# A change to a kernel

A Trainium2 kernel in raw Bass for eight cores. Each change is traced through the code before it is run; then its result is given, and at the end why.

## The inputs

From the reference program:

~~~python
D_MODEL = 1024
BATCH = 1
SEQ = 1024
DEPTH = 1
CHUNK = 64
D_MIX = D_MODEL
D_CONV = D_MIX // 2
CONV_WIDTH = 3
N_HEADS = 8
HEAD_DIM = (D_MIX - D_CONV) // N_HEADS
D_ATTN = N_HEADS * HEAD_DIM
ROT_DIM = HEAD_DIM // 4
ROPE_THETA = 500000.0
IDX_HEADS = 4
IDX_DIM = 64
IDX_ROT_DIM = IDX_DIM // 4
INDEX_TOPK = 256
Q_BLOCK = 128
EPS = 1e-6
SPLIT_SIZES = (
    D_CONV, D_CONV, D_CONV, D_CONV,
    D_ATTN, D_ATTN, D_ATTN, D_ATTN,
    IDX_HEADS * IDX_DIM, IDX_DIM, IDX_HEADS,
)
PROJ_DIM = sum(SPLIT_SIZES)
kernel_name = "hybrid_shortconv_dsa_sandwich"
_drawn_inputs = setup_inputs
def setup_inputs(seed: int = 0) -> dict:
    key = jax.random.key(seed)
    ks = jax.random.split(key, 7)
    x = jax.random.normal(ks[0], (BATCH, SEQ, D_MODEL), jnp.float32)
    norm_pre_g = 1.0 + 0.05 * jax.random.normal(ks[1], (DEPTH, D_MODEL), jnp.float32)
    w_in = jax.random.normal(ks[2], (DEPTH, D_MODEL, PROJ_DIM), jnp.float32) * (D_MODEL ** -0.5)
    conv_w = jax.random.normal(ks[3], (DEPTH, CONV_WIDTH, D_CONV), jnp.float32) * (CONV_WIDTH ** -0.5)
    w_out = jax.random.normal(ks[4], (DEPTH, D_MIX, D_MODEL), jnp.float32) * (D_MIX ** -0.5)
    norm_post_g = 1.0 + 0.05 * jax.random.normal(ks[5], (DEPTH, D_MODEL), jnp.float32)
    return {"x": x, "norm_pre_g": norm_pre_g, "w_in": w_in, "conv_w": conv_w,
            "w_out": w_out, "norm_post_g": norm_post_g}
def setup_inputs(seed=0):
    import zlib
    import numpy as np
    out = dict(_drawn_inputs(seed))
    spreads = {}
    factors = {}
    for name, (base, spread) in spreads.items():
        noise = np.random.default_rng([zlib.crc32(name.encode()), seed]).standard_normal(out[name].shape)
        drawn = base * np.exp(spread * noise) if base else spread * noise
        out[name] = __import__('jax').numpy.asarray(drawn.astype(out[name].dtype))
    for name, factor in factors.items():
        out[name] = (out[name] * factor).astype(out[name].dtype)
    return out
~~~

## The kernel

This version passes the check below. Parts that the changes do not touch are left out, as marked.

~~~python
from contextlib import ExitStack
import numpy as np
import concourse.bass as bass
from concourse import mybir
F32 = mybir.dt.float32
F32R = mybir.dt.float32r
BF16 = mybir.dt.bfloat16
F16 = mybir.dt.float16
I32 = mybir.dt.int32
I16 = mybir.dt.int16
U16 = mybir.dt.uint16
ALU = mybir.AluOpType
ACT = mybir.ActivationFunctionType
CORES = 8
BLOCK_OF_CORE = (0, 3, 4, 7, 1, 2, 5, 6)
P = 128
SEQ, DM = 1024, 1024
TILES = SEQ // P
KB = DM // P
HALF = 512
CHUNK = 64
TOPK = 256
HEADS, HD = 8, 64
IH = 4
ROT = 16
RH = ROT // 2
DC = 512
CB = DC // P
TAPS = 3
HALO = TAPS - 1
OWN = P + HALO
IQC = IH * HD + IH
PAIRS = HEADS // 2
BIG = 3.0e38
REFUSE = -3.3895314e38
EPS = 1e-6
SCALE = HD ** -0.5
IDX_SCALE = (HD ** -0.5) * (IH ** -0.5)
BITS = 16
RANK0 = 2.0 * TOPK
OVER = 4.0 * SEQ
WARM_UP = 9
K_UNITS = (0, 1, 2, 6)
Q_BLOCK, H_BLOCK, C_BLOCK, ZA_BLOCK, ZC_BLOCK, B_BLOCK = range(6)
BLOCK_COL = {"q": 4 * DC, "h": 0, "c": 2 * DC, "zc": 3 * DC, "b": DC, "za": 7 * DC}
Q_UNITS = (3, 4, 5, 7)
V_UNITS = tuple(range(8, 12))
OWN_UNITS = {0: Q_UNITS, **{b: tuple(range(8 + 4 * b, 12 + 4 * b)) for b in range(1, 6)}}
OUT_UNITS = tuple(range(32, 40))
CONV_UNITS = OWN_UNITS[H_BLOCK] + OWN_UNITS[C_BLOCK]
PLAIN_UNITS = (OWN_UNITS[ZC_BLOCK][2], OWN_UNITS[ZC_BLOCK][3])
WHOLE_UNITS = CONV_UNITS + PLAIN_UNITS
RING = 5
PLACES = (0, 1, 2, 3, 4, 0, 1, 3, 2, 4, 0, 3)
FIRST_TAIL = CONV_UNITS[-1] + 1
CONV_PLACES = (1, 2, 4, 0)
TAIL_PLACES = (6, 3, 1, 2, 4, 0, 5)
FIRST = 2 * P
def parts(*widths):
    at = [sum(widths[:n]) for n in range(len(widths) + 1)]
    return [slice(a, b) for a, b in zip(at, at[1:])]
GAIN_A, X_A, KI_A, W_A = parts(KB, HALF, HD, FIRST)
X_B, KI_B, W_B = parts(HALF, 3 * HD, FIRST)
KI_PARTS = (slice(0, 1), slice(1, 4), slice(4, 8))
def steps(text):
    names = [(word.rstrip(".0123456789"), word) for word in text.split()]
    return [(name, *(int(n) for n in word[len(name):].split(".") if n)) for name, word in names]
SP_STEPS = steps("""w20 w14 w15 w16 w17 w18 w19 w21 w22 w23 w24 w25 w26 w27 w28 w29 w30 w31 w32 w33 w34 w35 w36 w37 xr w38 w39""")
PE_STEPS = steps("""W1.0 W1.1 W1.2 W1.3 W2.0 W2.1 W2.2 W2.3 S0 W3.0 W3.1 S1 T0 W3.2 W3.3 T1 O0 W4.0 W4.1 S2 T2 O1 W4.2 W4.3 T3 O2
W5.0 W5.1 S3 W5.2 T4 W5.3 O3 T5 Y O4 F0 F1 T6 O5 F2 T7 F3 O6 F4 O7 F5 G0 G1""")
ACT_STEPS = steps("""h21 h22 h23 h24 e0 e1 h25 t0 e2 ta e3 t1 g0 g1 o0 h28 t2 o1 e4 g2 h29 e5 tc t3 g3 o2 h30 h31 h32 h33 e6 g4 g5
t4 e7 o3 h34 t5 h35 o4 g6 h36 t6 h37 o5 g7 h38 t7 h39 o6 o7""")
DVE_STEPS = steps("""u m0 m1 m2 p0 m3 r0 r1 ga p1 o0 r2 m4 p2 r3 o1 m5 gz p3 r4 o2 r5 m6 m7 p4 gb o3 r6 yq p5 o4 p6 r7 o5 p7 o6 o7""")
POOL_UNITS = tuple(n for n in range(20, 40) if n not in PLAIN_UNITS)
CONV_AFTER = 25
TASKS = {3: ["P"], 7: ["R4", "R5"], 8: ["R6", "R7"], 10: ["B"], 17: ["Q", "V0"], 18: ["V1"], 19: ["V2"], 21: ["V3"],
         24: ["V4"], 27: ["V5"], 28: ["H20"], 30: ["V6"], 31: ["V7"]}
V_BANK = (2, 5, 6, 0, 1, 3, 4, 7)
IDX_BANKS = (2, 5, 6)
K_BANK = (3, 5, 0, 3)
CONV_BANK = {H_BLOCK: 0, C_BLOCK: 4}
LOGITS = [(h, n) for h in range(IH) for n in range(2)]
def build(nc, t_in, out):
    ctx = ExitStack()
    base = [(nc.sbuf_base + 63) // 64 * 64]
    size = {F32: 4, F32R: 4, BF16: 2, F16: 2, I32: 4}
    def place(name, shape, dt, at=None):
        n = (size[dt] * int(np.prod(shape[1:])) + 31) // 32 * 32
        off = base[0] if at is None else at
        if at is None:
            base[0] += n
        assert off + n <= nc.sbuf_usable_end, (name, off, n, nc.sbuf_usable_end)
        return nc.alloc_sbuf_tensor_at(name, shape, dt, offset=off), off, off + n
    def sem(name):
        return ctx.enter_context(nc.semaphore(name))
    with ctx:
        xh, X, _ = place("xh", [P, KB, SEQ], F32R)
        xl, o_xl, x_end = place("xl", [P, KB, SEQ], F32R)
        xraw, _, _ = place("xraw", [P, KB, SEQ], F32, o_xl)
        KH, o_KH, _ = place("KH", [P, PAIRS, SEQ], F32R)
        KL, o_KL, _ = place("KL", [P, PAIRS, SEQ], F32R)
        rotG, _, _ = place("rotG", [P, SEQ], F32, o_KH + (PAIRS - 1) * 4 * SEQ)
        rotX, _, _ = place("rotX", [P, SEQ], F32, o_KH + (PAIRS - 2) * 4 * SEQ)
        Kf, _, _ = place("Kf", [P, PAIRS, SEQ], F32, o_KL)
        rows = [place(f"rows{t}", [P, DM], F32, (o_KH if t < 4 else o_KL) + 4 * DM * (t % 4))[0] for t in range(TILES)]
        VP, o_V, _ = place("VP", [P, TILES, HEADS, 2, HD], F32R)
        wlo, o_wlo, _ = place("wlo", [P, RING, 2 * HALF], F32R)
        wraw, _, _ = place("wraw", [P, RING, 2 * HALF], F32, o_wlo)
        whi, o_whi, _ = place("whi", [P, RING, 2 * HALF], F32R)
        whi_raw, _, _ = place("whi_raw", [P, RING, 2 * HALF], F32, o_whi)
        ident, _, _ = place("ident", [P, P], F32)
        ones, _, _ = place("ones", [P, P], F32)
        rbc, o_rbc, _ = place("rbc", [P, SEQ], F32)
        bias, _, o_high = place("bias", [P, SEQ], BF16, o_rbc)
        mE, _, _ = place("mE", [P, SEQ], BF16, o_rbc)
        mC, _, _ = place("mC", [P, SEQ], F16, o_high)
        junk_low, _, _ = place("junk_low", [P, SEQ], BF16, o_high)
        xo, o_xo, _ = place("xo", [P, 2, KB, P], F32R)
        xoh, xol = xo[:, 0, :, :], xo[:, 1, :, :]
        xg, _, _ = place("xg", [P, KB, OWN], F32)
        rotC, o_rot, _ = place("rotC", [P, SEQ], F32)
        rotS, _, _ = place("rotS", [P, SEQ], F32)
        QTh, _, _ = place("QTh", [P, PAIRS, P], F32R)
        QTl, _, _ = place("QTl", [P, PAIRS, P], F32R)
        key, o_key, _ = place("key", [P, SEQ], F32)
        kd, o_kd, _ = place("kd", [P, SEQ], F32)
        junk_high, _, _ = place("junk_high", [P, SEQ], BF16, o_kd)
        first_a, _, e = place("first_a", [P, W_A.stop], F32, o_key)
        first_b, _, e = place("first_b", [P, W_B.stop], F32, e)
        assert e <= o_kd + 4 * SEQ
        gain = first_a[:, GAIN_A]
        kt, _, _ = place("kt", [P, SEQ], I32, o_kd)
        adm2, _, _ = place("adm2", [P, SEQ], F32, o_kd)
        more = ((o_key, o_kd), (o_rot, o_rot + 4 * SEQ))
        more_raw = [place(f"more_raw{a}", [P, 2 * HALF], F32, o)[0] for a, (o, _) in enumerate(more)]
        more_lo = [place(f"more_lo{a}", [P, 2 * HALF], F32R, o)[0] for a, (o, _) in enumerate(more)]
        more_hi = [place(f"more_hi{a}", [P, 2 * HALF], F32R, o)[0] for a, (_, o) in enumerate(more)]
        def small(name, n):
            return place(name, [P, n], F32)[0]
        gp = small("gp", KB)
        taps, _, _ = place("taps", [P, CB, TAPS], F32)
        r2_diag, r2b = small("r2_diag", OWN), small("r2b", OWN)
        cosq, sinq = small("cosq", RH), small("sinq", RH)
        stdT, rstd = small("stdT", TILES), small("rstd", TILES)
        ssT = small("ssT", TILES)
        own = rstd[:, TILES - 1:TILES]
        half_rstd, half_rstd2, halo_rstd2 = small("half_rstd", 1), small("half_rstd2", 1), small("halo_rstd2", 1)
        eps, zero = small("eps", 1), small("zero", 1)
        wI = small("wI", IH)
        cnt, below, ge, cm, cand = (small(n, 1) for n in ("cnt", "below", "ge", "cm", "cand"))
        need, minus = small("need", 1), small("minus", 1)
        nmax, rsum, rinv = small("nmax", HEADS), small("rsum", HEADS), small("rinv", HEADS)
        sso, stdo, rstdo = small("sso", 4), small("stdo", 1), small("rstdo", 1)
        r1, r2 = small("r1", HEADS * RH), small("r2", HEADS * RH)
        wi2, _, e = place("wi2", [P, KB, P], F32R, o_V)
        kiraw, _, e = place("kiraw", [P, 4, HD], F32, e)
        iqh, o_iqh, e = place("iqh", [P, KB, IQC], F32R, e)
        iql, o_iql, e = place("iql", [P, KB, IQC], F32R, e)
        iqraw, _, _ = place("iqraw", [P, KB, IQC], F32, o_iql)
        kk, o_kk, e = place("kk", [P, SEQ], F32, e)
        assert e <= o_V + (TILES - 1) * 2 * 4 * DC
        kc, _, _ = place("kc", [P, SEQ], F32, o_kd)
        kiH, _, e = place("kiH", [P, SEQ], F32R, o_V)
        adm, _, e = place("adm", [P, SEQ], F32, e)
        qiH, _, e = place("qiH", [P, IH, P], F32R, e)
        qiL, o_qiL, e = place("qiL", [P, IH, P], F32R, e)
        iq, _, e = place("iq", [P, (IH + 1) * HD], F32, e)
        last_v = o_V + (TILES - 1) * 2 * 4 * DC
        assert e <= o_kk
        ks, _, _ = place("ks", [P, SEQ], F32, last_v)
        qs, _, _ = place("qs", [P, DC], F32, last_v)
        Pr, o_Pr, e = place("Pr", [P, 3, SEQ], F32, X)
        PT, o_PT, e = place("PT", [P, 2, TILES, 2, P], F32R, e)
        hT, _, e = place("hT", [P, CB, OWN], F32, e)
        u, _, e = place("u", [P, CB, OWN], F32, e)
        cv, _, e = place("cv", [P, CB, P], F32, e)
        cv1, _, e = place("cv1", [P, CB, P], F32, e)
        cv2, _, e = place("cv2", [P, CB, P], F32, e)
        tz, _, e = place("tz", [P, DC], F32, e)
        gz, _, e = place("gz", [P, DC], F32, e)
        ga, _, e = place("ga", [P, DC], F32, e)
        yf, _, e = place("yf", [P, PAIRS, P], F32, e)
        other, _, e = place("other", [P, 3, P], F32, e)
        yTh, _, e = place("yTh", [P, KB, P], F32R, e)
        yTl, _, e = place("yTl", [P, KB, P], F32R, e)
        assert e <= x_end
        over, _, _ = place("over", [P, SEQ], F32, o_Pr + 4 * SEQ)
# ... lines 188 to 191 left out
        banks = ctx.enter_context(nc.psum_tensor("banks", [P, 8, HALF], F32))
        pb = [banks[:, b, :] for b in range(8)]
        names = """gp_loaded ki_tables_loaded rope_loaded tables_loaded xg_loaded xo_loaded adm_loaded adm2_loaded taps_loaded xr_loaded gP_loaded
            wi_first ki_swapped stored consts_ready ident_ready x_hi x_lo wi_hi wi_lo iqw_hi iqw_lo
            w_hi w_lo v_w_hi xg_ready row_squares first_hi first_lo std_ready rstd_ready
# ... lines 197 to 201 left out
        S = {n: sem(n) for n in names}
# ... lines 203 to 210 left out
        def v_parts(t):
            return VP[:, t, :, 0, :], VP[:, t, :, 1, :]
        def s_bank(a):
            return 2 if a == 1 else 5 * (a % 2)
        def v_psum(t):
            return pb[V_BANK[t]].rearrange("p (a d) -> p a d", d=HD)
        def k_bank(b, n):
            return pb[K_BANK[b] + n]
        def ki_part(a):
            raw = (first_a[:, KI_A], first_b[:, KI_B])[a].rearrange("p (k d) -> p k d", d=HD) if a < 2 else kiraw[:]
            return raw, wi2[:, KI_PARTS[a], 0:HD], wi2[:, KI_PARTS[a], HD:P]
        def first_w(a):
            raw = (first_a[:, W_A], first_b[:, W_B])[a]
            return raw, whi[:, 0, a * FIRST:(a + 1) * FIRST], wlo[:, 0, a * FIRST:(a + 1) * FIRST]
        x_first = first_a[:, X_A], first_b[:, X_B]
        rest = slice(2 * FIRST, 2 * HALF)
        def junk_of(step):
            return junk_high if step < BITS else junk_low
        block = ctx.enter_context(nc.Block())
        def released(n):
            if n in K_UNITS:
                half, second = divmod(K_UNITS.index(n), 2)
                return (S["k_psum"], 4 * half + 4) if second else (S["k_half"], half + 1)
            if n in V_UNITS:
                return (S["v_unit"], n - V_UNITS[0] + 1) if n < V_UNITS[-1] else (S["v_psum"], TILES)
            if n in OUT_UNITS:
                return S["out_unit"], n - OUT_UNITS[0] + 1
            b, j = next((b, us.index(n)) for b, us in OWN_UNITS.items() if n in us)
            return (S["own_unit"], 3 * b + j + 1) if j < 3 else (S["own_psum"], b + 1)
        def place_of(n):
            if n in CONV_UNITS:
                return CONV_PLACES[CONV_UNITS.index(n) // 2]
            return PLACES[n] if n < len(PLACES) else TAIL_PLACES[(n - FIRST_TAIL) % len(TAIL_PLACES)]
        def in_hi_half(n):
            return n in CONV_UNITS and CONV_UNITS.index(n) % 2 == 1
        def unit_raw(n):
            a = place_of(n)
            if in_hi_half(n):
                return whi_raw[:, a, :]
            return wraw[:, a, :] if a < RING else more_raw[a - RING][:]
        def unit_lo(n):
            a = place_of(n)
            return wlo[:, a, :] if a < RING else more_lo[a - RING][:]
        def unit_hi(n):
            a = place_of(n)
            return whi[:, a, :] if a < RING else more_hi[a - RING][:]
        def unit_is_hi(n):
            if n in V_UNITS:
                return S["v_w_hi"], n - V_UNITS[0] + 1
            return S["w_hi"], sum(1 for m in range(n + 1) if m not in WHOLE_UNITS + V_UNITS)
        def unit_is_split(n):
            return S["w_lo"], sum(1 for m in range(n + 1) if m not in WHOLE_UNITS)
        def unit_arrived(n):
            if in_hi_half(n):
                return second_loaded[place_of(n)], 16
            return unit_loaded[place_of(n)], 16 * sum(1 for m in range(n + 1) if place_of(m) == place_of(n) and not in_hi_half(m))
# ... lines 267 to 281 left out
        def _(sp):
            def load_unit(n):
                if place_of(n) >= RING and n < FIRST_TAIL + len(TAIL_PLACES):
                    sp.wait_ge(*((S["bias_ready"], 1) if place_of(n) == RING else (S["k_rope"], 3)))
                elif n >= RING:
                    before = CONV_UNITS[0] if n in CONV_UNITS else n
                    sp.wait_ge(*released(max(m for m in range(before) if place_of(m) == place_of(n))))
                sp.dma_start(unit_raw(n), t_in["units"][n]).then_inc(unit_arrived(n)[0], 16)
            def load_x(k):
                sp.dma_start(xraw[:, k, :], t_in["xT"][k]).then_inc(x_loaded[k], 16)
            with nc.allow_non_contiguous_dma(reason="small tables"):
                def load_rows(t):
                    sp.dma_start(rows[t][:], t_in["x_rows"][t * P:(t + 1) * P, :]).then_inc(row_loaded[t], 16)
# ... lines 295 to 325 left out
                def gather_k(b):
                    sp.wait_ge(S["k_raw"], 2 * b + 2)
                    for r in range(2):
                        to, of = 2 * ROT * b + ROT * r, HD * r
                        sp.dma_start(rotG[to:to + ROT, :], Kf[of:of + ROT, b, :]).then_inc(S["k_gathered"], 16)
                        sp.dma_start(rotX[to:to + RH, :], Kf[of + RH:of + ROT, b, :]).then_inc(S["k_gathered"], 16)
                        sp.dma_start(rotX[to + RH:to + ROT, :], Kf[of:of + RH, b, :]).then_inc(S["k_gathered"], 16)
                def scatter_k(b):
                    sp.wait_ge(S["k_rope"], 3)
                    for r in range(2):
                        of, to = 2 * ROT * b + ROT * r, HD * r
                        sp.dma_start(Kf[to:to + ROT, b, :], rotG[of:of + ROT, :]).then_inc(k_back[b], 16)
                gather_k(0)
                gather_k(1)
                load_unit(8)
                load_unit(7)
                load_unit(9)
                load_unit(10)
                for a, table in enumerate((rotC, rotS)):
                    sp.dma_start(table[ROT:P, :], t_in["rot"][a][ROT:P, :]).then_inc(S["tables_loaded"], 16)
                load_unit(11)
                sp.dma_start(xg[:], t_in["own_T"]).then_inc(S["xg_loaded"], 16)
                sp.dma_start(taps[:], t_in["taps"]).then_inc(S["taps_loaded"], 16)
                sp.wait_ge(S["x_lo"], KB + 2)
                for a, x in enumerate((xh, xl)):
                    sp.dma_start(xo[:, a, :, :].bitcast(F32), x[:, :, SEQ - P:SEQ].bitcast(F32)).then_inc(S["xo_loaded"], 16)
                gather_k(2)
                gather_k(3)
                load_unit(12)
                load_unit(13)
                for b in range(PAIRS):
                    scatter_k(b)
                sp.wait_ge(S["search_step"], 2)
                sp.dma_start(adm2[:], t_in["admit"]).then_inc(S["adm2_loaded"], 16)
                for kind, *at in SP_STEPS:
                    if kind == "w":
                        load_unit(at[0])
                    if kind == "xr":
                        sp.wait_ge(S["own_psum"], 6)
                        sp.dma_start(xr[:], t_in["x_rows"][SEQ - P:SEQ, :]).then_inc(S["xr_loaded"], 16)
                        sp.dma_start(gP[:], t_in["post_gains"].to_broadcast((P, DM))).then_inc(S["gP_loaded"], 16)
                sp.wait_ge(S["out_ready"], 1)
                sp.dma_start(out[:, 0:HALF], oS[:, 0:HALF]).then_inc(S["stored"], 16)
                sp.wait_ge(S["stored"], 32)
        @block.gpsimd
        def _(pool):
            g = nc.gpsimd
            g.memset(ident[:], 0.0).then_inc(S["ident_ready"], 1)
            g.memset(ones[:], 1.0)
            g.memset(eps[:], EPS)
            g.memset(zero[:], 0.0).then_inc(S["consts_ready"], 1)
            pool.wait_ge(S["ident_ready"], 1)
            g.affine_select(out=ident[:], in_=ident[:], compare_op=ALU.not_equal, fill=1.0, base=0,
                            pattern=[[-1, P]], channel_multiplier=1).then_inc(S["ident_ready"], 1)
            def split_unit(n):
                pool.wait_ge(*unit_is_hi(n))
                g.tensor_tensor(unit_lo(n), unit_raw(n), unit_hi(n).bitcast(F32), ALU.subtract).then_inc(S["w_lo"], 1)
            pool.wait_ge(*unit_is_hi(0))
            g.tensor_tensor(wlo[:, 0, rest], wraw[:, 0, rest], whi[:, 0, rest].bitcast(F32), ALU.subtract).then_inc(S["w_lo"], 1)
            split_unit(1)
            def rotate_k():
                pool.wait_ge(S["ki_tables_loaded"], 32)
                pool.wait_ge(S["tables_loaded"], 32)
                pool.wait_ge(S["k_gathered"], 16 * 6 * PAIRS)
                g.tensor_tensor(rotX[:], rotX[:], rotS[:], ALU.mult).then_inc(S["k_rope"], 1)
                g.tensor_tensor(rotG[:], rotG[:], rotC[:], ALU.mult).then_inc(S["k_rope"], 1)
                pool.wait_ge(S["k_rope"], 2)
                g.tensor_tensor(rotG[:], rotG[:], rotX[:], ALU.add).then_inc(S["k_rope"], 1)
            def split_k(b):
                if b == 0:
                    for back in k_back:
                        pool.wait_ge(back, 32)
                g.tensor_scalar(KH[:, b, :], Kf[:, b, :], 1.0, None, ALU.mult).then_inc(S["k_hi"], 1)
                pool.wait_ge(S["k_hi"], b + 1)
                g.tensor_tensor(KL[:, b, :], Kf[:, b, :], KH[:, b, :].bitcast(F32), ALU.subtract).then_inc(S["k_lo"], 1)
            n = K_UNITS[2]
            pool.wait_ge(S["k2_hi"], 1)
            g.tensor_tensor(unit_lo(n)[:, 0:HALF], unit_raw(n)[:, 0:HALF], unit_hi(n)[:, 0:HALF].bitcast(F32), ALU.subtract).then_inc(S["k2_lo"], 1)
            pool.wait_ge(*unit_is_hi(n))
            g.tensor_tensor(unit_lo(n)[:, HALF:], unit_raw(n)[:, HALF:], unit_hi(n)[:, HALF:].bitcast(F32), ALU.subtract).then_inc(S["w_lo"], 1)
            pool.wait_ge(S["ki_rope"], 3)
            for n in range(2):
                cols = slice(n * HALF, (n + 1) * HALF)
                g.tensor_scalar(kiH[0:HD, cols], kk[0:HD, cols], 1.0, None, ALU.mult).then_inc(S["ki_hi"], 1)
            pool.wait_ge(S["ki_lo"], 2)
            for n in range(3, 10):
                split_unit(n)
            for n in (10, 11):
                pool.wait_ge(*unit_arrived(n))
                g.tensor_scalar(unit_hi(n), unit_raw(n), 1.0, None, ALU.mult).then_inc(S["v_w_hi"], 1)
                split_unit(n)
            pool.wait_ge(S["rope_loaded"], 32)
            pool.wait_ge(S["iq_rope"], 6)
            pool.wait_ge(S["q_ready"], 1)
            rotate(pool, g, qs[:], HEADS, S["q_rope"])
            pool.wait_ge(S["xg_loaded"], 16)
            pool.wait_ge(S["gp_loaded"], 16)
            g.tensor_tensor(xg[:], xg[:], gp[:].unsqueeze(2).to_broadcast((P, KB, OWN)), ALU.mult).then_inc(S["xg_ready"], 1)
            rotate_k()
            for b in range(PAIRS):
                split_k(b)
            def convolve():
                done = S["conv_step"]
                pool.wait_ge(S["taps_loaded"], 16)
                pool.wait_ge(S["u_ready"], 1)
                for tap, to in ((2, cv), (1, cv1), (0, cv2)):
                    g.tensor_tensor(to[:], u[:, :, tap:tap + P], taps[:, :, tap:tap + 1].to_broadcast((P, CB, P)), ALU.mult).then_inc(done, 1)
                pool.wait_ge(done, 2)
                g.tensor_tensor(cv[:], cv[:], cv1[:], ALU.add).then_inc(done, 1)
                pool.wait_ge(done, 4)
                g.tensor_tensor(cv[:], cv[:], cv2[:], ALU.add).then_inc(done, 1)
            for n in POOL_UNITS:
                if n == POOL_UNITS[1]:
                    pool.wait_ge(S["bias_ready"], 1)
                split_unit(n)
                if n == CONV_AFTER:
                    convolve()
        @block.tensor
        def _(pe):
            mm = nc.tensor.matmul
            def three(acc, lh, ll, rh, rl_, first, last):
                mm(acc, lh, rh, start=first, stop=False)
                mm(acc, lh, rl_, start=False, stop=False)
                return mm(acc, ll, rh, start=False, stop=last)
            def k_job(cb, n, k, unit, kk_):
                wh = unit_hi(unit).rearrange("p (k c) -> p k c", k=4)[:, kk_, (cb % 2) * P:(cb % 2 + 1) * P]
                wl = unit_lo(unit).rearrange("p (k c) -> p k c", k=4)[:, kk_, (cb % 2) * P:(cb % 2 + 1) * P]
                cols = slice(n * HALF, (n + 1) * HALF)
                return three(k_bank(cb, n), wh, wl, xh[:, k, cols], xl[:, k, cols], k == 0, k == KB - 1)
            pe.wait_ge(S["ident_ready"], 2)
            for _ in range(WARM_UP):
                mm(pb[7][:, 0:P], ident[:], ident[:], start=True, stop=True)
            pe.wait_ge(S["wi_lo"], 1)
            for n in range(2):
                cols = slice(n * HALF, (n + 1) * HALF)
                w_hi = [whi[:, 0, cb * P:(cb + 1) * P] for cb in range(2)]
                w_lo = [wlo[:, 0, cb * P:(cb + 1) * P] for cb in range(2)]
                pe.wait_ge(S["x_hi"], n + 1)
                mm(pb[n], wi2[:, 0, :], xh[:, 0, cols], start=True, stop=False)
                pe.wait_ge(S["first_hi"], 1)
                for cb in range(2):
                    mm(k_bank(cb, n), w_hi[cb], xh[:, 0, cols], start=True, stop=False)
                pe.wait_ge(S["x_lo"], n + 1)
                mm(pb[n], wi2[:, 0, :], xl[:, 0, cols], start=False, stop=False)
                for cb in range(2):
                    mm(k_bank(cb, n), w_hi[cb], xl[:, 0, cols], start=False, stop=False)
                pe.wait_ge(S["first_lo"], 1)
                for cb in range(2):
                    mm(k_bank(cb, n), w_lo[cb], xh[:, 0, cols], start=False, stop=False)
            for k in range(1, KB):
                if k in (1, 4):
                    pe.wait_ge(S["wi_lo"], 2 if k == 1 else 3)
                for n in range(2):
                    pe.wait_ge(S["x_lo"], 2 * k + n + 1 if k < 2 else k + 3)
                    cols = slice(n * HALF, (n + 1) * HALF)
                    mm(pb[n], wi2[:, k, :], xh[:, k, cols], start=False, stop=False)
                    i = mm(pb[n], wi2[:, k, :], xl[:, k, cols], start=False, stop=(k == KB - 1))
                    if k == KB - 1:
                        i.then_inc(S["ki_psum"], 1)
                if k == 1:
                    pe.wait_ge(S["first_lo"], 2)
                if k in (2, 4):
                    pe.wait_ge(*unit_is_split(k // 4))
                for cb in range(2):
                    for n in range(2):
                        i = k_job(cb, n, k, k // 4, k % 4)
                        if k == KB - 1:
                            i.then_inc(S["k_psum"], 1)
                        elif k == 3 and cb == n == 1:
                            i.then_inc(S["k_half"], 1)
            own_cols = slice(SEQ - P, SEQ)
            for k in range(KB):
                if k % 4 == 0:
                    pe.wait_ge(S["iqw_lo"], k // 4 + 1)
                acc = pb[2][:, 0:IQC]
                i = three(acc, xh[:, k, own_cols], xl[:, k, own_cols], iqh[:, k, :], iql[:, k, :], k == 0, k == KB - 1)
            i.then_inc(S["iq_psum"], 1)
            def own_unit(b, j, bank):
                n = OWN_UNITS[b][j]
                pe.wait_ge(*unit_is_split(n))
                hi, lo = unit_hi(n), unit_lo(n)
                for kk_ in range(2):
                    k = 2 * j + kk_
                    cols = slice(kk_ * HALF, (kk_ + 1) * HALF)
                    x_hi, x_lo = (xh[:, k, own_cols], xl[:, k, own_cols]) if b == Q_BLOCK else (xoh[:, k, :], xol[:, k, :])
                    i = three(pb[bank], x_hi, x_lo, hi[:, cols], lo[:, cols], k == 0, k == KB - 1)
                i.then_inc(S["own_unit"] if j < 3 else S["own_psum"], 1)
            def plain_unit(b, j, bank):
                n = OWN_UNITS[b][j]
                pe.wait_ge(*unit_arrived(n))
                for kk_ in range(2):
                    k = 2 * j + kk_
                    i = mm(pb[bank], xg[:, k, HALO:OWN], unit_raw(n)[:, kk_ * HALF:(kk_ + 1) * HALF], start=(k == 0), stop=(k == KB - 1))
                i.then_inc(S["own_unit"] if j < 3 else S["own_psum"], 1)
            def conv_unit(b, j):
                n = OWN_UNITS[b][j]
                pe.wait_ge(*unit_arrived(n))
                for k in (2 * j, 2 * j + 1):
                    for cb in range(CB):
                        cols = slice((k % 2) * HALF + cb * P, (k % 2) * HALF + (cb + 1) * P)
                        i = mm(pb[CONV_BANK[b] + cb][:, 0:OWN], unit_raw(n)[:, cols], xg[:, k, :], start=(k == 0), stop=(k == KB - 1))
                i.then_inc(S["own_unit"] if j < 3 else S["own_psum"], 1)
            def k_second(k, cb):
                unit = K_UNITS[2 + k // 4]
                if k == 0:
                    pe.wait_ge(S["k2_lo"], 1)
                if k in (2, 4):
                    pe.wait_ge(*unit_is_split(unit))
                for n in range(2):
                    if k == 0:
                        pe.wait_ge(S["ki_sum"] if cb == 2 else S["k_raw"], n + 1)
                    i = k_job(cb, n, k, unit, k % 4)
                    if k == KB - 1:
                        i.then_inc(S["k_psum"], 1)
                    elif k == 3 and cb == 3 and n == 1:
                        i.then_inc(S["k_half"], 1)
            def norm_rows():
                pe.wait_ge(S["consts_ready"], 1)
                pe.wait_ge(S["rstd_ready"], 1)
                for n, b in enumerate((7, 2)):
                    if b == 2:
                        pe.wait_ge(S["iq_ready"], 1)
                    for t in range(4):
                        i = nc.tensor.transpose(pb[b][:, t * P:(t + 1) * P], rstd[:, 4 * n + t:4 * n + t + 1].to_broadcast((P, P)), ident[:])
                    i.then_inc(S["rbc_psum"], 1)
            def logits(j):
                h, n = LOGITS[j]
                if j >= 3:
                    pe.wait_ge(S["key_step"], j - 2)
                cols = slice(n * HALF, (n + 1) * HALF)
                mm(pb[IDX_BANKS[j % 3]], qiH[:, h, :], kiH[:, cols], start=True, stop=False)
                mm(pb[IDX_BANKS[j % 3]], qiL[:, h, :], kiH[:, cols], start=False, stop=True).then_inc(S["logit_psum"], 1)
# ... lines 558 to 627 left out
            for kind, *at in PE_STEPS:
                a = at[0] if at else None
                if kind == "W":
# ... lines 631 to 634 left out
                    if a == C_BLOCK and j == 0:
                        pe.wait_ge(S["v_lo"], TILES)
                    if a == ZA_BLOCK and j == 0:
                        pe.wait_ge(S["u_ready"], 1)
                        pe.wait_ge(S["xo_loaded"], 32)
                    if a == ZC_BLOCK and j == 0:
                        pe.wait_ge(S["gated"], 1)
                    if a == B_BLOCK and j == 0:
# ... lines 643 to 645 left out
                    else:
                        (plain_unit if OWN_UNITS[a][j] in PLAIN_UNITS else own_unit)(a, j, 7)
                if kind == "S":
                    if a == 0:
# ... lines 650 to 716 left out
        def _(act):
            A = nc.scalar.activation
            def round_unit(n):
                act.wait_ge(*unit_arrived(n))
                if n == K_UNITS[2]:
                    A(unit_hi(n)[:, 0:HALF], unit_raw(n)[:, 0:HALF], ACT.Copy).then_inc(S["k2_hi"], 1)
                    A(unit_hi(n)[:, HALF:], unit_raw(n)[:, HALF:], ACT.Copy).then_inc(S["w_hi"], 1)
                    return
                A(unit_hi(n), unit_raw(n), ACT.Copy).then_inc(S["v_w_hi"] if n in V_UNITS else S["w_hi"], 1)
            nc.scalar.preload_act_table(ACT.Sqrt)
            def round_ki(a):
                raw, hi, _ = ki_part(a)
                A(hi, raw, ACT.Copy).then_inc(S["wi_hi"], 1)
            def round_first(a):
                raw, hi, _ = first_w(a)
                A(hi, raw, ACT.Copy).then_inc(S["first_hi"], 1)
            def round_x(k, raw, cols):
                A(xh[:, k, cols], raw, ACT.Copy, scale=gain[:, k:k + 1]).then_inc(S["x_hi"], 1)
            def square_rows(t):
                act.wait_ge(row_loaded[t], 16)
                A(rows[t][:], rows[t][:], ACT.Square, accum_out=ssT[:, t:t + 1]).then_inc(S["row_squares"], 1)
            half = [slice(n * HALF, (n + 1) * HALF) for n in range(2)]
            act.wait_ge(first_loaded[0], 16)
            round_x(0, x_first[0], half[0])
            round_first(0)
            act.wait_ge(first_loaded[1], 16)
            round_x(0, x_first[1], half[1])
            round_ki(1)
            round_first(1)
            act.wait_ge(x_loaded[1], 16)
            for n in range(2):
                round_x(1, xraw[:, 1, half[n]], half[n])
            act.wait_ge(*unit_arrived(0))
            A(whi[:, 0, rest], wraw[:, 0, rest], ACT.Copy).then_inc(S["w_hi"], 1)
            for k in range(2, KB):
                act.wait_ge(x_loaded[k], 16)
                round_x(k, xraw[:, k, :], slice(0, SEQ))
                if k == 3:
                    act.wait_ge(ki_w_loaded, 16)
                    round_ki(2)
                    round_unit(1)
            for t in range(4):
                square_rows(t)
            for a in range(2):
                act.wait_ge(iq_w_loaded[a], 16)
                A(iqh[:, 4 * a:4 * a + 4, :], iqraw[:, 4 * a:4 * a + 4, :], ACT.Copy).then_inc(S["iqw_hi"], 1)
            round_unit(2)
            for n in range(2):
                act.wait_ge(S["ki_psum"], n + 1)
                A(ks[0:HD, half[n]], pb[n][HD:P, :], ACT.Copy).then_inc(S["ki_tmp"], 1)
            square_rows(4)
            for t in range(5, TILES):
                square_rows(t)
            act.wait_ge(S["consts_ready"], 1)
            act.wait_ge(S["row_squares"], TILES)
            A(stdT[:], ssT[:], ACT.Sqrt, bias=eps[:], scale=1.0 / DM).then_inc(S["std_ready"], 1)
            act.wait_ge(S["iq_psum"], 1)
            act.wait_ge(S["rstd_ready"], 1)
            A(iq[:, 0:IH * HD], pb[2][:, 0:IH * HD], ACT.Copy, scale=own)
            A(wI[:], pb[2][:, IH * HD:IQC], ACT.Copy, scale=own).then_inc(S["iq_ready"], 1)
            for n, b in enumerate((7, 2)):
                act.wait_ge(S["rbc_psum"], n + 1)
                A(rbc[:, half[n]], pb[b], ACT.Copy).then_inc(S["rbc_ready"], 1)
            round_unit(3)
            act.wait_ge(S["qiT_psum"], 1)
            A(qiH[0:HD, :, :].rearrange("p h s -> p (h s)"), pb[2][0:HD, :], ACT.Copy).then_inc(S["qi_hi"], 1)
            act.wait_ge(S["qi_hi"], 1)
            A(qiH[HD:P, :, :], qiH[0:HD, :, :].bitcast(F32), ACT.Copy).then_inc(S["qi_hi"], 1)
            nc.scalar.preload_act_table(ACT.Exp)
            for j, (h, n) in enumerate(LOGITS):
                act.wait_ge(S["logit_psum"], j + 1)
                A(pb[IDX_BANKS[j % 3]], pb[IDX_BANKS[j % 3]], ACT.Relu, scale=IDX_SCALE).then_inc(S["relu_ready"], 1)
                if j == 2:
                    round_unit(4)
                if j == 5:
                    round_unit(5)
                    round_unit(6)
            for n in (7, 8, 9):
                round_unit(n)
            def task(s):
                if s[0] == "H":
                    round_unit(int(s[1:]))
                if s == "P":
                    act.wait_ge(S["own_psum"], 1)
                    A(qs[:], pb[7], ACT.Copy, scale=own).then_inc(S["q_ready"], 1)
                if s == "B":
                    act.wait_ge(S["r2_psum"], 1)
                    A(r2b[:], pb[7][:, 0:OWN], ACT.Copy).then_inc(S["r2_ready"], 1)
                if s[0] == "Q":
                    act.wait_ge(S["qT_psum"], 1)
                    A(QTh[:].rearrange("p b s -> p (b s)"), pb[7], ACT.Copy).then_inc(S["qT_hi"], 1)
                if s[0] == "V":
                    t = int(s[1:])
                    act.wait_ge(S["v_psum"], t + 1)
                    A(v_parts(t)[0], v_psum(t), ACT.Copy, scale=rstd[:, t:t + 1]).then_inc(S["v_hi"], 1)
            def count(step, src):
                act.wait_ge(S["cand_ready"], step + 1 + (step >= BITS))
                A(junk_of(step)[:, HALF:SEQ], src, ACT.Sign, scale=-1.0, bias=cand[:], accum_out=below[:]).then_inc(S["below_ready"], 1)
            act.wait_ge(S["key_step"], 14)
            for step in range(2 * BITS + 1):
                for s in TASKS.get(step, ()):
                    task(s)
                if step == BITS:
                    act.wait_ge(S["search_step"], 1)
                    A(kd[:], key[:].bitcast(I16)[:, 1::2], ACT.Identity, bias=need[:], scale=65536.0).then_inc(S["kd_ready"], 1)
                if step < 2 * BITS:
                    low = step >= BITS
                    count(step, key[:, HALF:SEQ] if low else key[:, HALF:SEQ].bitcast(I16)[:, 1::2])
                if step == 2 * BITS - 1:
                    act.wait_ge(S["cand_ready"], 2 * BITS + 2)
                    act.wait_ge(S["below_ready"], 2 * BITS)
                    act.wait_ge(S["sel_step"], 3 * 2 * BITS)
                    A(junk_low[:], key[:], ACT.Sign, scale=-1.0, bias=cand[:], accum_out=below[:]).then_inc(S["below_ready"], 1)
                    A(minus[:], cand[:], ACT.Copy, scale=-OVER).then_inc(S["over_step"], 1)
                    act.wait_ge(S["over_step"], 1)
                    act.wait_ge(S["v_psum"], TILES)
                    A(over[:], key[:], ACT.Identity, bias=minus[:], scale=OVER).then_inc(S["over_ready"], 1)
            for kind, *at in ACT_STEPS:
                a = at[0] if at else None
                if kind == "v":
                    task(f"V{a}")
                if kind == "h":
                    round_unit(a)
                if kind == "ta":
                    act.wait_ge(S["own_psum"], ZA_BLOCK + 1)
                    A(tz[:], pb[7], ACT.Tanh, scale=half_rstd[:]).then_inc(S["tz_ready"], 1)
                if kind == "tc":
                    act.wait_ge(S["own_psum"], ZC_BLOCK + 1)
                    act.wait_ge(S["gated"], 1)
                    A(tz[:], pb[7], ACT.Tanh, scale=half_rstd[:]).then_inc(S["tz_ready"], 1)
                if kind == "e":
                    act.wait_ge(S["s_masked"], a + 1)
                    A(Pr[:, a % 3, :], Pr[:, a % 3, :], ACT.Exp, bias=nmax[:, a:a + 1], scale=-1.0, accum_out=rsum[:, a:a + 1]).then_inc(S["p_ready"], 1)
                if kind == "t":
                    if a >= 2:
                        act.wait_ge(S["o_psum"], a - 1)
                    for hf in range(2):
                        act.wait_ge(S["t_psum"], 2 * a + hf + 1)
                        A(PT[:, a % 2, 4 * hf:4 * hf + 4, 0, :], pb[2 + hf].rearrange("p (j s) -> p j s", s=P), ACT.Copy).then_inc(S["t_hi"], 1)
                if kind == "o":
                    act.wait_ge(S["o_psum"], a + 1)
                    if a >= 2:
                        act.wait_ge(S["o_summed"], a - 1)
                    A(other[0:HD, a % 2, :], pb[4][HD:P, 0:P], ACT.Copy).then_inc(S["o_other"], 1)
                if kind == "g":
                    mine = slice(a * HD, (a + 1) * HD)
                    act.wait_ge(S["gated"], 1)
                    act.wait_ge(S["p_inv"], 2 * a + 2)
                    A(ga[:, mine], ga[:, mine], ACT.Copy, scale=rinv[:, a:a + 1]).then_inc(S["ga_scaled"], 1)
            nc.scalar.preload_act_table(ACT.Sqrt)
            act.wait_ge(S["t_lo"], 2 * HEADS)
            act.wait_ge(S["ya_lo"], PAIRS)
            for n in range(2):
                act.wait_ge(S["out_psum"], n + 1)
                A(sqo[:, n * HALF:(n + 1) * HALF], pb[n], ACT.Square, accum_out=sso[:, n:n + 1]).then_inc(S["out_sq"], 1)
            act.wait_ge(S["out_step"], 1)
            act.wait_ge(S["out_sq"], 2)
            A(stdo[:], sso[:, 1:2], ACT.Sqrt, bias=sso[:, 2:3], scale=1.0 / DM).then_inc(S["out_std"], 1)
            act.wait_ge(S["out_ready"], 2)
            nc.scalar.dma_start(out[:, HALF:DM], oS[:, HALF:DM]).then_inc(S["stored"], 16)
        @block.vector
        def _(dve):
            V = nc.vector
            def rest_of_ki(a):
                raw, hi, lo = ki_part(a)
                V.tensor_tensor(lo, raw, hi.bitcast(F32), ALU.subtract).then_inc(S["wi_lo"], 1)
            def rest_of_first(a):
                raw, hi, lo = first_w(a)
                dve.wait_ge(S["first_hi"], a + 1)
                V.tensor_tensor(lo, raw, hi.bitcast(F32), ALU.subtract).then_inc(S["first_lo"], 1)
            def rest_of_x(k, raw, cols):
                V.scalar_tensor_tensor(xl[:, k, cols], raw, gain[:, k:k + 1], xh[:, k, cols].bitcast(F32), ALU.mult, ALU.subtract).then_inc(S["x_lo"], 1)
            half = [slice(n * HALF, (n + 1) * HALF) for n in range(2)]
            dve.wait_ge(first_loaded[0], 16)
            V.tensor_scalar(ki_part(0)[1], ki_part(0)[0], 1.0, None, ALU.mult).then_inc(S["wi_first"], 1)
            dve.wait_ge(S["wi_first"], 1)
            rest_of_ki(0)
            dve.wait_ge(S["x_hi"], 1)
            rest_of_x(0, x_first[0], half[0])
            rest_of_first(0)
            dve.wait_ge(S["x_hi"], 2)
            rest_of_x(0, x_first[1], half[1])
            dve.wait_ge(S["wi_hi"], 1)
            rest_of_ki(1)
            rest_of_first(1)
            for k in range(1, KB):
                for n, cols in enumerate(half if k == 1 else (slice(0, SEQ),)):
                    dve.wait_ge(S["x_hi"], 3 + n if k == 1 else k + 3)
                    rest_of_x(k, xraw[:, k, cols], cols)
                if k == 3:
                    dve.wait_ge(S["wi_hi"], 2)
                    rest_of_ki(2)
            for a in range(2):
                dve.wait_ge(S["iqw_hi"], a + 1)
                V.tensor_tensor(iql[:, 4 * a:4 * a + 4, :], iqraw[:, 4 * a:4 * a + 4, :], iqh[:, 4 * a:4 * a + 4, :].bitcast(F32), ALU.subtract).then_inc(S["iqw_lo"], 1)
            def scale_k(j):
                b, n = divmod(j, 2)
                cols = slice(n * HALF, (n + 1) * HALF)
                dve.wait_ge(S["k_psum"], j + 1)
                dve.wait_ge(S["rbc_ready"], n + 1)
                V.tensor_tensor(Kf[:, b, cols], k_bank(b, n), rbc[:, cols], ALU.mult).then_inc(S["k_raw"], 1)
            def scale_h():
                dve.wait_ge(S["own_psum"], H_BLOCK + 1)
                dve.wait_ge(S["r2_ready"], 1)
                V.tensor_tensor(hT[:], banks[:, 0:CB, 0:OWN], r2b[:].unsqueeze(1).to_broadcast((P, CB, OWN)), ALU.mult).then_inc(S["h_ready"], 1)
            def rest_of_v(t):
                hi, lo = v_parts(t)
                dve.wait_ge(S["v_hi"], t + 1)
                V.scalar_tensor_tensor(lo, v_psum(t), rstd[:, t:t + 1], hi.bitcast(F32), ALU.mult, ALU.subtract).then_inc(S["v_lo"], 1)
            for n in range(2):
                dve.wait_ge(S["ki_tmp"], n + 1)
                V.tensor_tensor(kk[0:HD, half[n]], pb[n][0:HD, :], ks[0:HD, half[n]], ALU.add).then_inc(S["ki_sum"], 1)
            dve.wait_ge(S["ki_tables_loaded"], 32)
            dve.wait_ge(S["ki_sum"], 2)
            V.tensor_tensor(kc[0:ROT, :], kk[0:ROT, :], rotC[0:ROT, :], ALU.mult).then_inc(S["ki_rope"], 1)
            dve.wait_ge(S["std_ready"], 1)
            V.reciprocal(rstd[:], stdT[:]).then_inc(S["rstd_ready"], 1)
            dve.wait_ge(S["ki_swapped"], 32)
            V.tensor_tensor(ks[0:ROT, :], ks[0:ROT, :], rotS[0:ROT, :], ALU.mult).then_inc(S["ki_rope"], 1)
            dve.wait_ge(S["ki_rope"], 2)
            V.tensor_tensor(kk[0:ROT, :], kc[0:ROT, :], ks[0:ROT, :], ALU.add).then_inc(S["ki_rope"], 1)
            dve.wait_ge(S["rope_loaded"], 32)
            dve.wait_ge(S["iq_ready"], 1)
            V.memset(iq[:, IH * HD:(IH + 1) * HD], 0.0)
            rotate(dve, V, iq[:, 0:IH * HD], IH, S["iq_rope"])
            for j in range(2):
                scale_k(j)
# ... lines 944 to 959 left out
            KEY_STEP = S["key_step"]
            def add_head(j):
                h, n = LOGITS[j]
                dst, logit = key[:, half[n]], pb[IDX_BANKS[j % 3]]
                dve.wait_ge(S["relu_ready"], j + 1)
                if h == 0:
                    V.scalar_tensor_tensor(dst, logit, wI[:, 0:1], adm[:, half[n]], ALU.mult, ALU.add).then_inc(KEY_STEP, 1)
                else:
                    dve.wait_ge(KEY_STEP, j - 1)
                    V.scalar_tensor_tensor(logit if h == IH - 1 else dst, logit, wI[:, h:h + 1], dst, ALU.mult, ALU.add).then_inc(KEY_STEP, 1)
            def norm_key(n):
                V.tensor_tensor(key_psum[n], key_psum[n], rbc[:, half[n]], ALU.mult).then_inc(KEY_STEP, 1)
            def key_mask(n):
                V.tensor_scalar(kt[:, half[n]], key_psum[n].bitcast(I32), 31, 0x7fffffff, ALU.arith_shift_right, ALU.bitwise_and).then_inc(KEY_STEP, 1)
            def flip_key(n):
                V.tensor_tensor(key[:, half[n]].bitcast(I32), key_psum[n].bitcast(I32), kt[:, half[n]], ALU.bitwise_xor).then_inc(KEY_STEP, 1)
# ... lines 976 to 993 left out
            def task(s):
                if s[0] == "R":
                    scale_k(int(s[1:]))
                if s[0] == "V":
                    rest_of_v(int(s[1:]))
                if s[0] == "Q":
                    dve.wait_ge(S["qT_hi"], 1)
                    V.tensor_tensor(QTl[:].rearrange("p b s -> p (b s)"), pb[7], QTh[:].bitcast(F32).rearrange("p b s -> p (b s)"), ALU.subtract).then_inc(S["qT_lo"], 1)
            SM = S["search_step"]
# ... lines 1003 to 1105 left out
                    def y_high(h):
                        V.tensor_tensor(yTh[:, part[h], :], gate[h], cv[:, part[h], :], ALU.mult).then_inc(S["yc_hi"], 1)
                    def y_whole(h):
                        V.tensor_tensor(gate[h], gate[h], cv[:, part[h], :], ALU.mult).then_inc(S["y_conv"], 1)
                    def y_low(h):
                        dve.wait_ge(S["yc_hi"], h + 1)
                        dve.wait_ge(S["y_conv"], h + 1)
                        V.tensor_tensor(yTl[:, part[h], :], gate[h], yTh[:, part[h], :].bitcast(F32), ALU.subtract).then_inc(S["yc_lo"], 1)
# ... lines 1114 to 1134 left out
def kernel(x, norm_pre_g, w_in, conv_w, w_out, norm_post_g):
# ... lines 1136 to 1169 left out
        def own_last(a):
            return np.concatenate([np.zeros(a.shape[:-1] + (behind,), np.float32), a[..., 0:r.stop]], axis=-1)
# ... lines 1172 to 1183 left out
    aps = {n: nc.dram_tensor(n, a.shape, mybir.dt.from_np(a.dtype), kind="ExternalInput").ap() for n, a in maps[0].items()}
    out = nc.dram_tensor("out", (P, DM), F32, kind="ExternalOutput").ap()
# ... lines 1186 to 1189 left out
~~~

## The check

Each version is built for the chip and then run in the instruction-level simulator with its race detector on. The run must end, and the outputs must be finite and agree with the reference within bounds. A version can fail by a data race, a semaphore race, a deadlock, NaN or inf, wrong values, a read of memory that it has not written, or a refusal by the build. The simulator fills memory that was never written with NaN and refuses most reads of bytes that still belong to an earlier tile.

## Change 1, to the kernel above

~~~diff
--- before.py
+++ after.py
@@ -48,7 +48,7 @@
 OWN_UNITS = {0: Q_UNITS, **{b: tuple(range(8 + 4 * b, 12 + 4 * b)) for b in range(1, 6)}}
 OUT_UNITS = tuple(range(32, 40))
 CONV_UNITS = OWN_UNITS[H_BLOCK] + OWN_UNITS[C_BLOCK]
-PLAIN_UNITS = (OWN_UNITS[ZC_BLOCK][2], OWN_UNITS[ZC_BLOCK][3])
+PLAIN_UNITS = OWN_UNITS[ZA_BLOCK]
 WHOLE_UNITS = CONV_UNITS + PLAIN_UNITS
 RING = 5
 PLACES = (0, 1, 2, 3, 4, 0, 1, 3, 2, 4, 0, 3)
@@ -68,13 +68,13 @@
 SP_STEPS = steps("""w20 w14 w15 w16 w17 w18 w19 w21 w22 w23 w24 w25 w26 w27 w28 w29 w30 w31 w32 w33 w34 w35 w36 w37 xr w38 w39""")
 PE_STEPS = steps("""W1.0 W1.1 W1.2 W1.3 W2.0 W2.1 W2.2 W2.3 S0 W3.0 W3.1 S1 T0 W3.2 W3.3 T1 O0 W4.0 W4.1 S2 T2 O1 W4.2 W4.3 T3 O2
 W5.0 W5.1 S3 W5.2 T4 W5.3 O3 T5 Y O4 F0 F1 T6 O5 F2 T7 F3 O6 F4 O7 F5 G0 G1""")
-ACT_STEPS = steps("""h21 h22 h23 h24 e0 e1 h25 t0 e2 ta e3 t1 g0 g1 o0 h28 t2 o1 e4 g2 h29 e5 tc t3 g3 o2 h30 h31 h32 h33 e6 g4 g5
+ACT_STEPS = steps("""h24 e0 e1 h25 t0 e2 ta e3 t1 g0 g1 o0 h26 h27 h28 t2 o1 e4 g2 h29 e5 tc t3 g3 o2 h30 h31 h32 h33 e6 g4 g5
 t4 e7 o3 h34 t5 h35 o4 g6 h36 t6 h37 o5 g7 h38 t7 h39 o6 o7""")
 DVE_STEPS = steps("""u m0 m1 m2 p0 m3 r0 r1 ga p1 o0 r2 m4 p2 r3 o1 m5 gz p3 r4 o2 r5 m6 m7 p4 gb o3 r6 yq p5 o4 p6 r7 o5 p7 o6 o7""")
 POOL_UNITS = tuple(n for n in range(20, 40) if n not in PLAIN_UNITS)
 CONV_AFTER = 25
 TASKS = {3: ["P"], 7: ["R4", "R5"], 8: ["R6", "R7"], 10: ["B"], 17: ["Q", "V0"], 18: ["V1"], 19: ["V2"], 21: ["V3"],
-         24: ["V4"], 27: ["V5"], 28: ["H20"], 30: ["V6"], 31: ["V7"]}
+         24: ["V4"], 27: ["V5"], 30: ["V6"], 31: ["V7"]}
 V_BANK = (2, 5, 6, 0, 1, 3, 4, 7)
 IDX_BANKS = (2, 5, 6)
 K_BANK = (3, 5, 0, 3)
@@ -435,7 +435,7 @@
                 pool.wait_ge(done, 4)
                 g.tensor_tensor(cv[:], cv[:], cv2[:], ALU.add).then_inc(done, 1)
             for n in POOL_UNITS:
-                if n == POOL_UNITS[1]:
+                if n == POOL_UNITS[0]:
                     pool.wait_ge(S["bias_ready"], 1)
                 split_unit(n)
                 if n == CONV_AFTER:
~~~

### Trace

1. The diff, in order.
 - `PLAIN_UNITS` changes from (26, 27) to `OWN_UNITS[ZA_BLOCK]` = (20, 21, 22, 23), which moves `WHOLE_UNITS` and the `w_hi`/`w_lo` counts.
 - `ACT_STEPS` drops h21, h22, h23 and adds h26, h27 before h28.
 - `TASKS` loses step 28, `H20`.
 - The Pool `bias_ready` wait moves from `POOL_UNITS[1]` to `POOL_UNITS[0]`.

2. Do the counts still match? `WHOLE_UNITS` is now 12..23. `POOL_UNITS` is 24..39.
 - `w_hi`: units 0..9 give 10, so `unit_is_hi(24)` is 11, 26 is 13 and 39 is 26. ACT issues h24, h25, h26, h27, h28, h29, h30..h39, sixteen roundings in ascending order: 10 + 16 = 26.
 - `w_lo`: units 0..11 give 12, so `unit_is_split(24)` is 13, 27 is 16 and 39 is 28. Pool produces 24..39 in order. The counts agree.

3. Which places hold the units? With `FIRST_TAIL` = 20 the places run 20→6, 21→3, 22→1, 23→2, 24→4, 25→0, 26→5, 27→6, 28→3, 29→1, 30→2, 31→4. These do not depend on `PLAIN_UNITS`.

4. Are bytes of 20..23 overwritten while PE reads them raw? `plain_unit` waits `unit_arrived(n)`: unit 20 waits 16 on place 6.
 - Place 6 is next loaded by unit 27, after `released(20)` = `own_unit` 3*3+0+1 = 10.
 - Unit 28 waits `own_unit` 11, unit 29 waits 12, and unit 30 waits `own_psum` 4.
 - `plain_unit` increments these on its last matmul, and matmuls complete in program order. No later load can raise the place semaphore before PE has passed its own wait. No rounding or subtraction touches 20..23 any more. Closed.

5. Is raw data in those places safe on arrival? Unit 21 waits `v_psum` 8 (unit 11), 22 waits `own_unit` 5 (unit 13), 23 waits `own_psum` 2 (unit 15). Unit 20 waits `k_rope` 3, after Pool's reads of `rotC` and `rotS`. Closed.

6. Units 26 and 27 now get a hi half.
 - `more_hi[0]` starts at `o_kd`, shared with `kd`, `adm2`, `kt` and `junk_high`. Could h26 overwrite a live `adm2`? Its load waits `bias_ready` 1, and h26 follows e3 on ACT, which waits `s_masked` 4; DVE masks only after the search in its program. ACT's own `junk_high` writes end at step 15.
 - `more_hi[1]` for 27 lies on `rotS`. Its readers end by `k_rope` 3, which SP waited for before w20, and h27 waits for w27's arrival. Unit 20 no longer writes there.
 - The lo halves overwrite their raw data after `w_hi`. The next loads, 33 and 34, wait `released(26)` and `released(27)`, PE's last reads. Closed.

7. Does ZA compute the same thing? `xg` is x times `gp`, columns `HALO:OWN` being the 128 own rows, the same scaled rows as `xoh + xol`; the old block accumulated both forms in one bank for ZC, so their scales agree. Start is at k = 0 (unit 20), stop at k = 7 (unit 23). The operands are both F32, the output 128 by 512, one bank. ZC is now split throughout, with `xo` loaded (`xo_loaded` 32 at ZA j = 0). `xg` was already consumed by the conv units; the initial `xg_ready` wait lies in the partly omitted "W" code.

8. Which ordering did the dropped `unit_is_split(20)` wait provide? For bank 7, the last users before C are `QTh`/`QTl`, `r2b` and V tile 7. PE waits `v_lo` 8 before C and `u_ready` before ZA; DVE reaches "u" after waiting `qT_hi`, `r2_ready` and `v_hi`, so ACT's reads are ordered too. The old wait also implied `k_lo` 4 before S1. The S waits are left out, but S0 already ran before W3.0 and needs its own wait for K.

9. Is there a cycle? h24 needs w24, which waits `own_unit` 8 (W2.1); W2.0 needs `v_lo` 8, whose ACT parts end at step 31, before h24. h25 needs `own_psum` 3 (W2.3). PE then runs W3.0..W3.3 with no rounding needed, so `ta` gets `own_psum` 4.
 - After o0 (PE's O0, before W4.0), h26 needs `bias_ready`, h27 `own_unit` 10, h28 `own_unit` 11, all earlier.
 - Pool runs 24, 25, `convolve` (u_ready, already given), 26, 27. W4.0 needs `w_lo` 13, W4.2 needs 15 and W4.3 needs 16; none waits on a later PE step. e4 needs S2, after W4.1, which is independent of h26.
 - The earlier Pool wait on `bias_ready` comes after `split_k`, so nothing printed that the search needs is behind it. Closed.

10. Weighing: counts, releases and queue orders close. The riskiest new access is ACT's h26 write over the `kd`/`adm2` bytes, held by `act.wait_ge(S["s_masked"], a + 1)` and the `bias_ready` wait before its load. The remaining doubt is a K wait in the omitted S code. The forecast is a pass.

Verdict before the run: it passes the check (chance of passing: 90 in 100).

### Result

The version failed with a data race.

~~~text
RaceCondition: Single-core race (core 0)
WRITE(over_154) without proper synchronization with prior op READ(xh_49) that updates xo_loaded to 16, but this WRITE only waited on xo_loaded >= 0. The prior op is SDMA packets on HWDGE queue of SP (qSPDynamicHW) engines 0,1,2,3,4,5,6,7,8,9,10,11,12,13,14,15 (#56 on engine 0).
Prior Instruction I-230 :  SP DMACopy wait:S[x_lo]>=10 out=[dt.float32@xo_77_set:[[2048, 128], [128, 8], [1, 128]]] in=[dt.float32@xh_49_set+896:[[8192, 128], [1024, 8], [1, 128]]] queue=qSPDynamicHW mode=Copy oob_is_err=True cce_op=AluOpType.bypass single_packet=False ant_dge_precooked=False  update:S[xo_loaded]+=16
Current Instruction I-1692 : ACT Activation wait:S[v_psum]>=8 out=[dt.float32@over_154_set:[[1024, 128], [1, 1024]]] in=[dt.float32@key_83_set:[[1024, 128], [1, 1024]], dt.float32@minus_117_set:[[1, 128], [1, 1]], 4096, 0] func=ActivationFunctionType.Identity  update:S[over_ready]++1
~~~

## Trying a fix

The message pairs SP's copy of `xh[:, :, SEQ - P:SEQ]` into `xo` with ACT's write of `over`. `over` starts at `o_Pr + 4 * SEQ`, exactly `xh[:, 1, :]`; nothing shows ACT that the copy's read of columns 896 to 1023 is finished. ACT waits only for `v_psum` 8, which covers PE's reads, not this DMA. Formerly `H20` at step 28 waited for unit 20, loaded after the copy on the same queue and spread over the same 16 engines, whose rings put its writes after the copy's reads. Removing `H20` from `TASKS` removed that order; h24 comes after `over`. ACT needs the completion of both copies, `xo_loaded` 32, before this write; restoring `H20` would undo the purpose. Printed DVE writers such as `yTh` follow PE's wait for unit 12, loaded after the copies, and need no mending.

~~~diff
--- before.py
+++ after.py
@@ -831,4 +831,5 @@
                     act.wait_ge(S["over_step"], 1)
                     act.wait_ge(S["v_psum"], TILES)
+                    act.wait_ge(S["xo_loaded"], 32)
                     A(over[:], key[:], ACT.Identity, bias=minus[:], scale=OVER).then_inc(S["over_ready"], 1)
             for kind, *at in ACT_STEPS:
~~~

Both `xo` copies add 16, so 32 orders `over` after all their reads. No count changes. A deadlock is unlikely: SP issues the copies right after unit 11, `xg` and `taps`, behind `x_lo` 10, and ACT has already waited for all V tiles, which need unit 11. The remaining risk is a second race hidden by this one, around the new hi halves of units 26 and 27 or in left-out lines that relied on `H20`. A pass is likely. Chance of passing: 86 in 100.

The patched version passed the check.

The run confirms that one wait on `xo_loaded` 32 cures the race, and the check found no second fault behind it; the patched version was not run on a chip. The whole change is kept. The count of 32 also holds `over` for the copy of `xl`, but both copies raise one semaphore, and 16 would not prove the first complete. That PE's W steps wait for unit 12 rests partly on left-out lines.

## Why change 1 failed

The case is decided by what a DMA's read needs before another engine rewrites its source: a wait that shows the read finished. Before the change, that was an accident of queue order. Within one ring, a later packet's write comes after an earlier packet's read, so the arrival of unit 20 also showed that the copies had read their source. The Trainium skill's DMA page gives this guarantee for reads only; its full-count rule is what the patch rests on.

On a chip a late copy would put `over` values into `xoh`, which the split ZC and B units use. The copy is issued early, so a collision is improbable but not excluded; not run.

The trace in hindsight. Step 8 asked only what the dropped `unit_is_split(20)` wait on PE had provided. No step asked what ACT lost with `28: ["H20"]`, namely `act.wait_ge(*unit_arrived(n))`. Step 7 accepted `xo_loaded` 32 at ZA for PE's reads and never looked for writers over the copy's source. Step 10's statement that the queue orders close was therefore false, and so was its choice of the h26 write as riskiest.

Step 2 also miscounted. Units 8 and 9 are `V_UNITS` and count on `v_w_hi`, so `w_hi` is 8 after unit 7; `unit_is_hi(24)` is 9, 26 is 11 and 39 is 24. Both sides shift by two, so its agreement still holds.

To carry over. When a change removes or delays a wait on a DMA's arrival, list the later writes on that engine, and those on engines ordered only through it, and check whether any overwrites the source of an earlier DMA whose read only this wait showed to be finished.
